# A change to a kernel

A Trainium2 kernel in raw Bass. Each change is traced through the code before it is run; then its result is given, and at the end why.

## The inputs

From the reference program:

~~~python
D_MODEL = 1024
BATCH = 1
SEQ = 256
DEPTH = 2
DEC_BATCH = 1
DEC_SEQ = 64
PAST_LEN = 512
CHUNK = 64
N_EVEN = (DEPTH + 1) // 2
N_ODD = DEPTH // 2
EPS = 1e-6
A_HEADS = 8
A_HEAD_DIM = 64
A_W = A_HEADS * A_HEAD_DIM
IDX_HEADS = 4
IDX_DIM = 64
TOPK_MAX = 256
Q_BLOCK = 64
N_BUCKETS = 32
MAX_DISTANCE = 128
B_HEADS = 4
B_KEY_DIM = 64
B_VAL_DIM = 128
B_KW = B_HEADS * B_KEY_DIM
B_VW = B_HEADS * B_VAL_DIM
B_GATE_RANK = 16
B_GATE_TAU = 16.0
C_HEADS = 8
C_HEAD_DIM = 128
C_W = C_HEADS * C_HEAD_DIM
CONV_WIDTH = 4
CONV_CH = 3 * C_W
D_FF = 2816
EVEN_SIZES = (A_W, A_W, A_W, IDX_HEADS * IDX_DIM, IDX_DIM, IDX_HEADS, B_KW, B_KW, B_VW, B_VW, B_GATE_RANK)
EVEN_IN = 3 * A_W + IDX_HEADS * IDX_DIM + IDX_DIM + IDX_HEADS + 2 * B_KW + 2 * B_VW + B_GATE_RANK
ODD_SIZES = (CONV_CH, C_W, C_HEADS, C_HEADS)
ODD_IN = CONV_CH + C_W + 2 * C_HEADS
kernel_name = 'streaming_dsa_gla_gdn_macaron_step'
~~~

The reference program's inputs, by name, type and shape:

~~~text
x_prompt: float32 [1, 256, 1024]
x_sample: float32 [1, 64, 1024]
cache_attn_k: float32 [1, 1, 512, 8, 64]
cache_attn_v: float32 [1, 1, 512, 8, 64]
cache_idx_k: float32 [1, 1, 512, 64]
state_gla: float32 [1, 1, 4, 64, 128]
state_delta: float32 [1, 1, 8, 128, 128]
state_conv: float32 [1, 1, 3, 3072]
ffn_norm: float32 [2, 2, 1024]
ffn_w_gate: float32 [2, 2, 1024, 2816]
ffn_w_up: float32 [2, 2, 1024, 2816]
ffn_w_down: float32 [2, 2, 2816, 1024]
mix_norm: float32 [2, 1024]
ev_w_in: float32 [1, 1024, 3412]
ev_q_norm: float32 [1, 64]
ev_k_norm: float32 [1, 64]
rel_bias: float32 [32, 8]
ev_gate_w2: float32 [1, 16, 256]
ev_gate_b2: float32 [1, 256]
ev_gla_norm: float32 [1, 128]
ev_w_out: float32 [1, 1024, 1024]
od_w_in: float32 [1, 1024, 4112]
od_conv_w: float32 [1, 4, 3072]
od_a_log: float32 [1, 8]
od_dt_bias: float32 [1, 8]
od_norm: float32 [1, 128]
od_w_out: float32 [1, 1024, 1024]
~~~

## The kernel

This version passes the check below. Parts that the changes do not touch are left out, as marked.

~~~python
from contextlib import ExitStack
import concourse.bass as bass
from concourse import mybir
ALU = mybir.AluOpType
ACT = mybir.ActivationFunctionType
F32 = mybir.dt.float32
F32R = mybir.dt.float32r
AX = mybir.AxisListType.X
P = 128
D = 1024
KT = D // P
TP, TS = 256, 64
T = TP + TS
# ... lines 14 to 16 left out
NCH = T // CH
# ... lines 18 to 20 left out
EPS = 1e-6
# ... lines 22 to 25 left out
A_H, A_D, A_PAIRS = 8, 64, 4
# ... lines 27 to 31 left out
C_H, C_D, C_PAIRS = 8, 128, 4
N_BUCKETS, MAX_DIST = 32, 128
# ... lines 34 to 45 left out
T_QI, T_KI, T_AB, T_Q, T_K, T_QB, T_KB, T_VB, T_V, T_RB = 0, 2, 3, 4, 8, 12, 14, 16, 20, 24
N_EV = 2 * len(EV_LOADS)
OD_TILES = list(range(8, 16)) + list(range(0, 8)) + list(range(16, 32))
N_OD = len(OD_TILES)
GU_FFN = [0, 22 + 14, 22 + 14 + 22, 22 + 14 + 22 + 22 + 16]
GU_EV = 22
# ... lines 52 to 57 stand in the diff
def bucket_runs():
    def bucket(rel):
        n, half = abs(rel), N_BUCKETS // 2
        exact = half // 2
        if n >= exact:
            j = max(j for j in range(half - exact + 1) if n ** exact >= exact ** exact * (MAX_DIST // exact) ** j)
            n = min(half - 1, exact + j)
        return n + (half if rel > 0 else 0)
# ... lines 66 to 73 left out
def build(nc, I, O):
    with ExitStack() as ctx:
# ... lines 76 to 93 left out
        xT, _ = place("xT", KT, T)
# ... lines 95 to 102 left out
        rs, _ = place("rs", 1280)
# ... lines 104 to 110 left out
        def bank(b, n=512, at=0):
            return PS[:, b * 512 + at:b * 512 + at + n]
        def banks(b, m, n):
            return PS[:, b * 512:(b + m) * 512].rearrange("p (a c) -> p a c", a=m)[:, :, 0:n]
        def view(t, at, *dims):
            n = 1
            for d in dims:
                n *= d
            flat = t[:, at:at + n]
            if len(dims) == 1:
                return flat
            names = "abcd"[:len(dims)]
            return flat.rearrange(f"p ({' '.join(names)}) -> p {' '.join(names)}",
                                  **{n_: d for n_, d in zip(names, dims)})
        act = view(RA, 0, FT, T)
        squares = view(RA, 0, KT, T)
# ... lines 127 to 142 left out
        square = view(RB, n, T); n += T
# ... lines 144 to 193 left out
        Dm = view(RB, n, NCH, C_PAIRS, P); n += 2560
# ... lines 195 to 200 left out
        colG = view(RB, n, 2, NCH, C_PAIRS); n += 40
        egc = view(RB, n, NCH, C_PAIRS); n += 20
        ncol = view(RB, n, NCH, C_PAIRS); n += 20
        bhalf = view(RB, n, NCH, C_PAIRS); n += 20
        klc = view(RB, n, NCH, C_PAIRS); n += 20
# ... lines 206 to 209 left out
        cv = view(RB, n, 3, C_PAIRS, NCH, P); n += 24 * T
# ... lines 211 to 213 left out
        uT = view(RB, n, NCH, C_PAIRS, P); n += 2560
        At = view(RB, n, NCH, C_PAIRS, P); n += 2560
        Kl = view(RB, n, NCH, C_PAIRS, P); n += 2560
        lm_at = n
        Lm = view(RB, n, NCH, C_PAIRS, P); n += 2560
        Vb = Lm
        assert n <= high_at, n
        tT = view(RA, 0, NCH, C_PAIRS, P)
        yT = view(RA, 2560, NCH, C_PAIRS, P)
        vnew = view(RA, 5120, C_PAIRS, 2, P)
        Rr = view(RA, 6144, C_PAIRS, P)
# ... lines 225 to 236 left out
        tanh_g = view(rs, 0, 2, T)
        gated = view(rs, 640, 2, T)
# ... lines 239 to 263 left out
        sq_done, total_ready, norm_sum, norm_recip, norm_rstd, h_ready = (sem(s) for s in (
            "sq_done", "total_ready", "norm_sum", "norm_recip", "norm_rstd", "h_ready"))
        consts = sem("consts")
        params_in, x_in, caches_in, small_in, out_sem = (sem(s) for s in (
            "params_in", "x_in", "caches_in", "small_in", "out_sem"))
# ... lines 269 to 314 left out
                if DN_FFN[f] <= n < DN_FFN[f] + KT:
                    return lo_done, halves_before(f, FT + n - DN_FFN[f] + 1)
            return dn_done, n + 1
        X_FFN = [0, 16, 24, 40]
        X_EV, X_OD = 8, 32
# ... lines 320 to 326 stand in the diff
        s = {k: sem("ev_" + k) for k in names.split()}
        names = ("evac ab_in ab_pe conv th silu zero_v masks g1 g2 g_rows col_pe cols_ready row_pe "
                 "row_used dexp sq sum recip rstd kq_ready kk_pe kk_used kt_evac vt_pe "
                 "vt_evac t1 u1_pe u1_evac bm y_pe y_evac t_pe u_pe t_upd u_upd cs_pe cs_evac eg qe ks_pe r_ready "
                 "vn_pe vn_evac o_pe s_pe s_upd osq osum orecip orstd osp zt og states ds_in gexp spread")
# ... lines 332 to 334 left out
        def _(sp):
            def load_gu(n):
                if n >= 2:
                    sp.wait_ge(*gu_free(n - 2))
                for dst, src in gu_source(n):
                    sp.dma_start(dst, src).then_inc(gu_loaded[n % 2], 16)
            def load_dn(n):
                if n >= 2:
                    sp.wait_ge(*dn_free(n - 2))
                dst, src = dn_source(n)
                sp.dma_start(dst, src).then_inc(dn_loaded[n % 2], 16)
            def ffn(f, following):
                wg, wu = ffn_w(I["ffn_w_gate"], f), ffn_w(I["ffn_w_up"], f)
                with sp.Fori(1, FT // 2) as i:
                    for slot in range(2):
                        sp.wait_ge(lo_done, halves_before(f, slot - 1) + 4 * i)
                        for j, w in enumerate((wg, wu)):
                            dst = gu[:, slot, j * 1024:(j + 1) * 1024].rearrange("p (k c) -> p k c", k=KT)
                            sp.dma_start(dst, w[:, :, bass.ds(256 * i + P * slot, P)]).then_inc(gu_loaded[slot], 16)
# ... lines 354 to 359 left out
                with sp.Fori(1, KT // 2) as i:
                    for slot in range(2):
                        sp.wait_ge(lo_done, halves_before(f, FT + slot - 1) + 4 * i)
                        sp.dma_start(dn[:, slot, :].rearrange("p (k c) -> p k c", k=FT),
                                     wd[:, :, bass.ds(256 * i + P * slot, P)]).then_inc(dn_loaded[slot], 16)
# ... lines 365 to 370 stand in the diff
            sp.dma_start(ipn, I["cache_idx_k"][0, 0].rearrange("(t p) d -> p t d", p=P)).then_inc(caches_in, 16)
            sp.dma_start(Sg5,
                         I["state_gla"][0, 0].rearrange("(a b) d e -> a (b d) e", b=2).rearrange("a q e -> q a e")).then_inc(caches_in, 16)
            sp.dma_start(w2[0:B_RANK, :], I["ev_gate_w2"][0]).then_inc(caches_in, 16)
            ffn(0, GU_EV)
# ... lines 376 to 379 left out
            sp.wait_ge(gu_done, GU_EV + len(EV_LOADS))
# ... lines 381 to 385 left out
            sp.wait_ge(x_upd, X_FFN[1] + 2)
            sp.wait_ge(out_sem, 16 * 8)
            sp.dma_start(Sd[:, 1, :, :], I["state_delta"][0, 0].rearrange("h d e -> d h e")).then_inc(o["ds_in"], 16)
            ffn(2, GU_OD)
            sp.wait_ge(x_upd, X_OD + 2)
            for at, c0, width in ((0, 4 * D, 16), (16, 4 * D, 16), (32, 4 * D + C_H, C_H)):
                sp.dma_start(wab[:, :, at:at + width],
# ... lines 393 to 397 left out
            sp.wait_ge(gu_done, GU_OD + 16)
# ... lines 399 to 404 left out
        def _(pe):
            mm, tr = pe.matmul, pe.transpose
            def prologue():
                pe.wait_ge(consts, 1)
                pe.wait_ge(x_in, 32)
                for i in range(3):
                    rows = P if i < 2 else TS
                    for half in range(2):
                        for k in range(4):
                            ins = tr(bank(2 * i + half)[:, k * P:k * P + rows],
                                     xnat[0:rows, i, (4 * half + k) * P:(4 * half + k + 1) * P], ident[0:rows, 0:rows])
                        ins.then_inc(pro_pe, 1)
                pe.wait_ge(params_in, 16 * 11)
                tr(bank(6)[:, 0:54], rs[0:54, 0:P], ident[0:54, 0:54])
                tr(bank(6)[:, 54:150], rs[0:96, P:2 * P], ident[0:96, 0:96])
                tr(bank(6)[:, 150:222], rs[0:72, 2 * P:3 * P], ident[0:72, 0:72]).then_inc(pro_pe, 1)
            def norm(r):
                if r == 0:
                    pe.wait_ge(pro_evac, 7)
                    for k in range(KT):
                        if k % 2 == 0:
                            pe.wait_ge(sq_done, k // 2 + 1)
                        ins = mm(bank(6, T), ones[:, :], squares[:, k, :], start=(k == 0), stop=(k == KT - 1))
# ... lines 428 to 495 left out
            def even():
# ... lines 497 to 507 left out
                for l in range(len(EV_LOADS)):
# ... lines 509 to 513 left out
                    if l == 5:
                        combine_x()
                    if l == 6:
                        raw_scores_y()
                    if l == 7:
                        combine_y()
# ... lines 520 to 527 stand in the diff
                attention()
                pe.wait_ge(s["ob_ready"], 4)
                pe.wait_ge(s["pv_evac"], 5)
                project_out(DN_EV, X_EV)
            def key_token_rows():
                pe.wait_ge(s["ev_evac"], T_KI + 1)
# ... lines 534 to 549 left out
            def combine_x():
                pe.wait_ge(s["raw_used"], 1)
                pe.wait_ge(s["dwi_ready"], 1)
# ... lines 553 to 561 left out
            def combine_y():
                pe.wait_ge(s["raw_used"], 2)
                pe.wait_ge(s["comb_used"], 1)
                weigh(4, bank(7)[CH:P, :], lambda p: rYS[:, p, 0:512])
                weigh(4, bank(4)[CH:P, 0:64], lambda p: rYS[:, p, 512:NK_S])
                weigh(1, bank(4)[0:CH, 128:256], lambda p: rY1[:, p, :], s["comb"])
            def head_sums(squared, free, n_free, done):
                pe.wait_ge(free, n_free)
                for p in range(4):
                    pe.wait_ge(squared, p + 1)
# ... lines 572 to 578 stand in the diff
            def token_rows():
                pe.wait_ge(s["ev_evac"], N_EV)
                pe.wait_ge(s["k_ready"], 4)
                pe.wait_ge(s["gate_used"], 1)
                for name, first, src, done in (("v", 0, T_V, s["vtr"]), ("k", 4, T_K, s["ktr"])):
                    for i in range(3):
# ... lines 585 to 589 left out
            def gla():
                pe.wait_ge(s["q_ready"], 8)
# ... lines 592 to 686 left out
                values(3)
                scores(4)
                turn(4)
                values(4)
            def odd():
                for l in range(16):
# ... lines 693 to 712 stand in the diff
                value_rows((4,))
                recurrence()
                pe.wait_ge(o["og"], NCH)
                project_out(DN_OD, X_OD)
            def gates():
                pe.wait_ge(o["ab_in"], 48)
# ... lines 719 to 730 left out
            def gate_rows(half):
                if half == 0:
                    pe.wait_ge(o["cols_ready"], 1)
                else:
                    pe.wait_ge(o["row_used"], 1)
                    pe.wait_ge(o["eg"], 1)
                for h in range(4):
                    ins = mm(bank(4 + h, T), ident[0:C_H, 4 * half + h:4 * half + h + 1].to_broadcast([C_H, P]),
                             growv(2)[0:C_H, :], start=True, stop=True)
                ins.then_inc(o["row_pe"], 1)
# ... lines 741 to 747 stand in the diff
                             start=True, stop=True)
                ins.then_inc(o["sum"], 1)
            def key_rstd(g):
                pe.wait_ge(o["rstd"], g + 1)
                if g:
                    pe.wait_ge(o["kq_ready"], g)
                for u in range(10):
                    ins = mm(PS[:, 2048 + u * P:2048 + (u + 1) * P], hcol[:, g, u:u + 1].to_broadcast([P, P]),
                             ident[:, :], start=True, stop=True)
                ins.then_inc(o["spread"], 1)
# ... lines 758 to 761 left out
            def key_products():
                pe.wait_ge(o["kq_ready"], 4)
                for c in range(NCH):
# ... lines 765 to 767 left out
                    for p in range(C_PAIRS):
# ... lines 769 to 772 left out
            def first_inverse():
                for c in range(NCH):
                    pe.wait_ge(o["t1"], c + 1)
                    if c == 0:
                        pe.wait_ge(o["kt_evac"], NCH)
                    else:
                        pe.wait_ge(o["u1_evac"], c)
                    for p in range(C_PAIRS):
                        ins = tr(bank(7)[:, p * P:(p + 1) * P], tT[:, c, p, :], ident[:, :])
                    ins.then_inc(o["u1_pe"], 1)
            def double_inverse(level):
                def y(c):
# ... lines 785 to 790 left out
                    for p in range(C_PAIRS):
                        ins = mm(bank(4 + m % 2)[:, p * P:(p + 1) * P], Dm[:, c, p, :], uT[:, c, p, :], start=True, stop=True)
                    ins.then_inc(o["y_pe"], 1)
                def tu(c):
# ... lines 795 to 798 left out
                    if level < 4:
                        if m:
                            pe.wait_ge(o["t_upd"], m)
                        for p in range(C_PAIRS):
# ... lines 803 to 806 left out
                    for p in range(C_PAIRS):
                        ins = mm(bank(7)[:, p * P:(p + 1) * P], tT[:, c, p, :], yT[:, c, p, :], start=True, stop=True)
                    ins.then_inc(o["u_pe"], 1)
                if level == 0:
                    pe.wait_ge(o["u1_evac"], NCH)
# ... lines 812 to 817 left out
            def value_rows(chunks):
                for c in chunks:
# ... lines 820 to 824 left out
                    for p in range(C_PAIRS):
                        ins = tr(bank(c % 4)[:, p * P:(p + 1) * P], cv[:, 2, p, c, :], ident[:, :])
                    ins.then_inc(o["vt_pe"], 1)
            def out_sums(n_):
                pe.wait_ge(o["osq"], n_ + 1)
                for p in range(C_PAIRS):
# ... lines 831 to 833 left out
            def out_rstd(n_):
# ... lines 835 to 837 left out
                for p in range(C_PAIRS):
# ... lines 839 to 841 left out
            def recurrence():
                pe.wait_ge(o["u_upd"], 5 * NCH)
                pe.wait_ge(o["vt_evac"], NCH)
                pe.wait_ge(o["qe"], C_PAIRS)
# ... lines 846 to 848 left out
                for n_, c in enumerate(CHUNK_ORDER):
# ... lines 850 to 854 left out
                    for p in range(C_PAIRS):
# ... lines 856 to 863 left out
                    for p in range(C_PAIRS):
                        ins = mm(bank(1)[:, p * P:(p + 1) * P], uT[:, c, p, :], Rr[:, p, :], start=True, stop=True)
# ... lines 866 to 869 left out
                    for p in range(C_PAIRS):
# ... lines 871 to 877 left out
                    for p in range(C_PAIRS):
# ... lines 879 to 895 left out
            def epilogue():
                pe.wait_ge(x_upd, X_FFN[3] + 2 + KT)
                for i in range(3):
                    rows = P if i < 2 else TS
                    for half in range(2):
                        for k in range(4):
                            ins = tr(bank(2 * i + half)[0:rows, k * P:(k + 1) * P],
                                     xT[:, 4 * half + k, i * P:i * P + rows], ident[:, :])
# ... lines 904 to 914 left out
        def _(sc):
            act_ = sc.activation
            steps = [0]
            def link(ins):
                steps[0] += 1
                ins.then_inc(act_step, 1)
                sc.wait_ge(act_step, steps[0])
            def copy(out, in_, scale=1.0):
                return act_(out, in_, ACT.Copy, scale=scale)
            def prologue():
# ... lines 925 to 930 left out
                for r0, r1, at, src in rows:
                    sc.dma_start(rs[r0:r1, at:at + P], src).then_inc(params_in, 16)
                for row, name in ((C_QN, "ev_q_norm"), (C_KN, "ev_k_norm")):
                    for par in range(2):
                        sc.dma_start(rs[row:row + 1, par * A_D:(par + 1) * A_D], I[name]).then_inc(params_in, 16)
# ... lines 936 to 939 left out
                for i in range(3):
                    n_ = P if i < 2 else TS
                    for half in range(2):
                        sc.wait_ge(pro_pe, 2 * i + half + 1)
                        copy(xT[:, 4 * half:4 * half + 4, i * P:i * P + n_],
                             bank(2 * i + half).rearrange("p (k c) -> p k c", k=4)[:, :, 0:n_]).then_inc(pro_evac, 1)
                sc.wait_ge(pro_pe, 7)
                copy(cols[:, 0:222], bank(6, 222)).then_inc(pro_evac, 1)
            def root(r):
                sc.wait_ge(norm_recip, r + 1)
                act_(rstd, rstd, ACT.Sqrt).then_inc(norm_rstd, 1)
            def split_gate_up(f, slot, c, i):
# ... lines 952 to 965 left out
                for j in range(2):
                    copy(w_parts[:, slot, 0, j * 1024:(j + 1) * 1024], gu[:, slot, j * 1024:(j + 1) * 1024])\
                        .then_inc(hi_done, 1)
            def split_down(f, slot, m, i):
# ... lines 970 to 975 left out
                for j in range(2):
                    w = slice(j * FT * P // 2, (j + 1) * FT * P // 2)
                    copy(w_parts[:, slot, 0, w], dn[:, slot, w]).then_inc(hi_done, 1)
            def split_mix(n, t):
# ... lines 980 to 984 left out
                for half in range(2):
                    if t >= 2 and half == 0:
# ... lines 987 to 989 left out
                    copy(w_mix[:, j, 0, half * 512:(half + 1) * 512].rearrange("p (k c) -> p k c", k=4),
                         raw[:, 4 * half:4 * half + 4, :]).then_inc(mix_hi, 1)
            def h_high(r, h32):
                for k in range(KT):
                    sc.wait_ge(h_made, KT * (r // 3) + k + 1)
                    copy(h_hi[:, k, :], h32[:, k, :]).then_inc(h_hi_done, 1)
            def ffn(f, gain, x_base):
                def tanh(slot, c, i):
                    sc.wait_ge(scaled, FT * f + 1 + c + 2 * i)
# ... lines 999 to 1009 stand in the diff
                with sc.Fori(0, FT // 2 - 1) as i:
                    split_gate_up(f, 0, 2, i)
                    tanh(1, 1, i)
                    split_gate_up(f, 1, 3, i)
                    tanh(0, 2, i)
# ... lines 1015 to 1022 left out
            def even():
                split_mix(GU_EV, 0)
                split_mix(GU_EV, 1)
                for p in range(A_PAIRS):
                    sc.wait_ge(s["kct_pe"], p + 1)
                    copy(kcT[:, p, :], bank(p)).then_inc(s["kct_evac"], 1)
                sc.wait_ge(s["kct_pe"], 5)
                copy(kiT[0:IDX_D, TP:TP + PAST], bank(7)[0:IDX_D, :])
                copy(kiT[IDX_D:P, TP:TP + PAST], bank(7)[0:IDX_D, :]).then_inc(s["kct_evac"], 1)
                root(NORM_EV)
                h_high(NORM_EV, h32_even)
                for l, tiles in enumerate(EV_LOADS):
                    for j, done in ((0, gu_half), (1, gu_done)):
# ... lines 1036 to 1039 left out
                        if T_VB <= t < T_VB + 4:
                            dst = vbx[:, (t - T_VB) // 2, :, (t % 2) * CH:(t % 2 + 1) * CH]
                            copy(dst, bank(t % 4, T).rearrange("p (c t) -> p c t", t=CH)).then_inc(s["ev_evac"], 1)
                        else:
                            copy(pr[0:w, t, :], bank(t % 4, T)[0:w, :]).then_inc(s["ev_evac"], 1)
# ... lines 1045 to 1049 left out
                    if l == 5:
                        for p in range(4):
                            sc.wait_ge(s["ev_evac"], T_Q + p + 1)
                            act_(sqE[:, p, :], pr[:, T_Q + p, :], ACT.Square).then_inc(s["qsq"], 1)
# ... lines 1054 to 1059 left out
                    if l == 9:
                        sc.wait_ge(s["qsum"], 1)
                        for p in range(4):
                            act_(sqE[:, p, :], pr[:, T_K + p, :], ACT.Square).then_inc(s["ksq"], 1)
                        sc.wait_ge(s["qk_recip"], 1)
                        act_(rs[:, 0:4 * T], rs[:, 0:4 * T], ACT.Sqrt).then_inc(s["qk_rstd"], 1)
                    if l == 11:
                        sc.wait_ge(s["qk_recip"], 2)
                        act_(rs[:, 0:4 * T], rs[:, 0:4 * T], ACT.Sqrt).then_inc(s["qk_rstd"], 1)
                sc.wait_ge(s["g_neg"], 1)
                link(act_(gx2, gx2, ACT.Exp))
                act_(gx2, gx2, ACT.Ln, bias=1.0).then_inc(s["g_ln"], 1)
                for name, dst, first in (("v", vtok, 0), ("k", ktok, 4)):
                    for i in range(3):
                        n_ = P if i < 2 else TS
                        sc.wait_ge(s[name + "tr"], i + 1)
                        copy(dst[0:n_, i, :], bank(first + i)[0:n_, :]).then_inc(s[name + "tok_evac"], 1)
# ... lines 1077 to 1084 left out
                copy(vp, PS[:, 0:1280].rearrange("p (u e) -> p u e", e=P)).then_inc(s["vp_evac"], 1)
                sc.wait_ge(s["kl_pe"], 1)
                copy(kl_bd, PS[:, 1536:2816].rearrange("p (a c e) -> p a c e", a=2, e=P)).then_inc(s["kl_evac"], 1)
                sc.wait_ge(s["go_pe"], 1)
                for p in range(B_PAIRS):
                    copy(oT[:, 4 + 2 * p:6 + 2 * p, :].rearrange("p a (c t) -> p c a t", t=CH),
# ... lines 1091 to 1093 left out
                act_(sqE, oT[:, 4:8, :], ACT.Square).then_inc(s["gsq"], 1)
# ... lines 1095 to 1097 left out
                act_(rs[:, 0:4 * T], rs[:, 0:4 * T], ACT.Sqrt).then_inc(s["grstd"], 1)
# ... lines 1099 to 1104 left out
                def turned(b):
# ... lines 1106 to 1109 left out
                    for kt, bk in enumerate([[4], [5], [4, 5], [4, 5], [5, 6, 7, 0, 1]][b]):
                        w = min(P, nk - kt * P)
                        ins = copy(pT[0:w, pt_slot(b) + kt, :], bank(bk)[0:w, :])
# ... lines 1113 to 1124 left out
            def odd():
                def tile_out(t):
# ... lines 1127 to 1130 left out
                    if t < 24:
                        if t >= 4:
                            sc.wait_ge(o["conv"], t - 3)
                        copy(qp[:, t % 4, 3:259], bank(t % 4, TP))
                        copy(qp[:, t % 4, 262:326], bank(t % 4)[:, TP:T]).then_inc(o["evac"], 1)
                    else:
                        copy(zT[:, t - 24, :], bank(t % 4, T)).then_inc(o["evac"], 1)
# ... lines 1138 to 1142 left out
                def square(g):
                    sc.wait_ge(o["silu"], 4 * g + 4)
                    if g:
                        sc.wait_ge(o["sum"], g)
                    act_(sq4, group(g), ACT.Square).then_inc(o["sq"], 1)
                def root(g):
                    sc.wait_ge(o["recip"], g + 1)
                    act_(hcol[:, g, :], hcol[:, g, :], ACT.Sqrt).then_inc(o["rstd"], 1)
# ... lines 1151 to 1154 left out
                    act_(growv(3)[0:C_H, :], growv(3)[0:C_H, :], ACT.Exp)
                    link(act_(growv(1)[0:C_H, :], growv(1)[0:C_H, :], ACT.Exp))
                    act_(growv(1)[0:C_H, :], growv(1)[0:C_H, :], ACT.Ln, bias=1.0).then_inc(o["g2"], 1)
                for t in range(N_OD):
                    tile_out(t)
                    if t == 1:
# ... lines 1161 to 1204 stand in the diff
                        sc.wait_ge(o["y_pe"], m + 1)
                        if level:
                            sc.wait_ge(o["u_pe"], m - NCH + 1)
                        copy(yT[:, c, :, :], bank(4 + m % 2).rearrange("p (a c) -> p a c", a=4)).then_inc(o["y_evac"], 1)
                sc.wait_ge(o["bm"], 25)
                for c in range(NCH):
                    sc.wait_ge(o["vt_pe"], c + 1)
                    for p in range(C_PAIRS):
                        ins = copy(Vb[:, c, p, :], bank(c % 4)[:, p * P:(p + 1) * P], bhalf[:, c, p:p + 1])
# ... lines 1214 to 1219 left out
                for n_, c in enumerate(CHUNK_ORDER):
# ... lines 1221 to 1223 left out
                    for par in range(2):
                        h = slice(par * CH, (par + 1) * CH)
                        ins = copy(vnew[h, :, par, :], bank(1)[h, :].rearrange("p (a e) -> p a e", a=4))
# ... lines 1227 to 1231 left out
                    copy(oT[:, :, c * CH:(c + 1) * CH], bank(2).rearrange("p (h t) -> p h t", t=CH))
                    act_(sqO, bank(2), ACT.Square).then_inc(o["osq"], 1)
                root_out(NCH - 1)
                sc.wait_ge(o["cs_pe"], 1)
                copy(csr[0:6, 0:2048], PS[0:6, 0:2048])
                copy(csr[0:6, 2048:3072], PS[0:6, 3072:4096]).then_inc(o["cs_evac"], 1)
            def epilogue():
                for i in range(3):
                    n_ = P if i < 2 else TS
                    for half in range(2):
                        sc.wait_ge(pro_pe, 7 + 2 * i + half + 1)
                        copy(ytok[0:n_, i, half * 512:(half + 1) * 512], bank(2 * i + half)[0:n_, :])\
# ... lines 1244 to 1253 left out
            root(NORM_OD)
# ... lines 1255 to 1260 left out
        def _(ve):
            tt, ts, stt, cp = ve.tensor_tensor, ve.tensor_scalar, ve.scalar_tensor_tensor, ve.tensor_copy
            steps = [0]
            def link(ins):
                steps[0] += 1
                ins.then_inc(dve_step, 1)
                ve.wait_ge(dve_step, steps[0])
            def mean_square_recip(r):
                ve.wait_ge(norm_sum, r + 1)
                link(ts(rstd, bank(6, T), 1.0 / D, EPS, ALU.mult, ALU.add))
                ve.reciprocal(rstd, rstd).then_inc(norm_recip, 1)
                ve.wait_ge(norm_rstd, r + 1)
            def norm(r, gain, h32, h_lo_):
                mean_square_recip(r)
                for k in range(KT + 1):
                    if k < KT:
                        stt(h32[:, k, :], xT[:, k, :], cols[:, gain + k:gain + k + 1], rstd, ALU.mult, ALU.mult)\
# ... lines 1278 to 1282 left out
            def split(f, raw, slot, c, i):
                for j in range(2):
                    half = raw[:, slot, j * raw.shape[2] // 2:(j + 1) * raw.shape[2] // 2]
                    w = slice(j * raw.shape[2] // 2, (j + 1) * raw.shape[2] // 2)
                    ve.wait_ge(hi_done, halves_before(f, c) + 1 + j + 4 * i)
                    tt(w_parts[:, slot, 1, w], half, w_parts[:, slot, 0, w].bitcast(F32), ALU.subtract).then_inc(lo_done, 1)
            def ffn(f, gain):
                act_hi_32 = act_hi[:, :].bitcast(F32)
                mids = (2 * FT + KT) * f
                def activate(slot, c, i):
# ... lines 1293 to 1297 left out
                    stt(gated[:, slot, :], tanh_g[:, slot, :], 1.0, gated[:, slot, :], ALU.add, ALU.mult)\
# ... lines 1299 to 1307 left out
                def residual(slot, m, i):
# ... lines 1309 to 1312 left out
                    stt(xm, tanh_g[:, slot, :], 0.25, xm, ALU.mult, ALU.add).then_inc(x_upd, 1)
                xf = xT[:, :, :].rearrange("p k t -> p (k t)")
                for k in range(KT):
                    ve.wait_ge(h_hi_done, KT * NORM_FFN[f] + k + 1)
                    stt(h_lo[:, k, :], xT[:, k, :], cols[:, gain + k:gain + k + 1], h_hi[:, k, :].bitcast(F32),
# ... lines 1318 to 1338 left out
            def residual(base_dn):
                for m in range(KT):
                    ve.wait_ge((dn_half, dn_done)[m % 2], half_count(base_dn, m))
                    tt(xT[:, m, :], bank(4 + m % 2, T), xT[:, m, :], ALU.add).then_inc(x_upd, 1)
# ... lines 1343 to 1346 left out
            def even():
# ... lines 1348 to 1370 left out
                tt(dwi, istk.unsqueeze(1).to_broadcast([P, 10, CH]),
                   wcol.rearrange("p c a -> p (c a)").unsqueeze(2).to_broadcast([P, 10, CH]), ALU.mult)\
                    .then_inc(s["dwi_ready"], 1)
# ... lines 1374 to 1377 left out
                def penalty(pen, work):
                    ts(pen[0:CH, :], work, TAKEN, -BIG, ALU.not_equal, ALU.mult)
                    return ts(pen[CH:P, :], work, TAKEN, -BIG, ALU.not_equal, ALU.mult)
# ... lines 1381 to 1384 left out
                cp(workX[0:CH, 0:192], bank(7)[0:CH, 0:192]).then_inc(s["comb_used"], 1)
                ve.wait_ge(s["comb_used"], 1)
# ... lines 1387 to 1390 left out
                cp(workY[CH:P, 0:512], bank(7)[CH:P, :])
                cp(workY[CH:P, 512:NK_S], bank(4)[CH:P, 0:64])
                cp(workY[0:CH, 0:128], bank(4)[0:CH, 128:256]).then_inc(s["comb_used"], 1)
                ve.wait_ge(s["comb_used"], 2)
                take8(workY, TOP_P // 8)
# ... lines 1396 to 1402 stand in the diff
                take8(workY, left // 2)
                ve.wait_ge(s["qk_rstd"], 1)
                ve.wait_ge(s["zero"], 2)
                for p in range(A_PAIRS):
                    for par in range(2):
                        h = slice(par * A_D, (par + 1) * A_D)
                        ins = stt(qbd[h, :, p, par * CH:(par + 1) * CH],
                                  pr[h, T_Q + p, :].rearrange("p (c t) -> p c t", t=CH), cols[h, C_QN:C_QN + 1],
                                  rs[h, p * T:(p + 1) * T].rearrange("p (c t) -> p c t", t=CH), ALU.mult, ALU.mult)
                        ins.then_inc(s["q_ready"], 1)
                ve.wait_ge(s["q_ready"], 8)
                head_rstd(s["ksum"], 2)
                take8(workY, left - left // 2)
                link(penalty(penS, workY[CH:P, :]))
                ve.wait_ge(s["qk_rstd"], 2)
                for p in range(A_PAIRS):
                    stt(pr[:, T_K + p, :], pr[:, T_K + p, :], cols[:, C_KN:C_KN + 1], rs[:, p * T:(p + 1) * T],
                        ALU.mult, ALU.mult).then_inc(s["k_ready"], 1)
                ve.wait_ge(s["gate_pe"], 1)
                for j in range(2):
                    ins = ts(gx[:, j, :], bank(4 + j, T), cols[:, C_B2 + j:C_B2 + j + 1], None, ALU.add)
                ins.then_inc(s["gate_used"], 1)
                ve.wait_ge(s["gate_used"], 1)
                stt(gx2, gx, -1.0, gx, ALU.mult, ALU.min).then_inc(s["g_neg"], 1)
                ve.wait_ge(s["g_ln"], 1)
                link(stt(gx, gx, 0.0, gx2, ALU.min, ALU.subtract))
                for p in range(B_PAIRS):
                    for c in range(NCH):
                        w = slice(c * CH, (c + 1) * CH)
                        ins = ve.tensor_tensor_scan(gB[:, p, w], ones[:, 0:CH], gx[:, p, w], 0.0, ALU.mult, ALU.add)
# ... lines 1433 to 1460 left out
                for c in (4, 0, 1, 2, 3):
                    src, dst = (5, 6) if c == 4 else (c, c + 1)
                    for p in range(B_PAIRS):
                        u = p * NCH + c
                        ins = stt(Sg(dst)[:, p, :], Sg(src)[:, p, :], es[:, p, c:c + 1], PS[:, u * P:(u + 1) * P],
                                  ALU.mult, ALU.add)
# ... lines 1467 to 1470 left out
                link(ts(view(rs, 0, 4, T), banks(0, 4, T), 1.0 / B_V, EPS, ALU.mult, ALU.add))
                ve.reciprocal(rs[:, 0:4 * T], rs[:, 0:4 * T]).then_inc(s["grecip"], 1)
# ... lines 1473 to 1475 left out
                stt(th, th, 1.0, pr[:, T_RB:T_RB + 4, :].rearrange("p a b -> p (a b)"), ALU.add, ALU.mult)
                link(stt(oT[:, 4:8, :], oT[:, 4:8, :], cols[:, C_GLA:C_GLA + 1], view(rs, 0, 4, T), ALU.mult, ALU.mult))
# ... lines 1478 to 1480 left out
                def logits(b):
# ... lines 1482 to 1488 left out
                    if b < 4:
# ... lines 1490 to 1492 left out
                        ins = stt(L, src, A_D ** -0.5, biasT[:, :, k0:NK_S], ALU.mult, ALU.add)
                    else:
                        nk = NK_S
                        stt(L[:, :, 0:512], PS[:, 0:2048].rearrange("p (a c) -> p a c", a=4), A_D ** -0.5,
                            biasT[:, :, 0:512], ALU.mult, ALU.add)
                        ins = stt(L[:, :, 512:NK_S], bank(4, 256).rearrange("p (a c) -> p a c", a=4), A_D ** -0.5,
                                  biasT[:, :, 512:NK_S], ALU.mult, ALU.add)
                    ins.then_inc(s["l_done"], 1)
                    ve.wait_ge(s["l_done"], b + 1)
                    if b:
                        pen = (None, pen1, pen2, pen3, penS)[b]
                        link(tt(L, L, pen.unsqueeze(1).to_broadcast([P, A_PAIRS, nk]), ALU.add))
                    link(ve.tensor_reduce(mx[:, b, 0, :], L, AX, ALU.max))
                    ts(mx[:, b, 1, :], mx[:, b, 0, :], -1.0, None, ALU.mult).then_inc(s["nmx"], 1)
# ... lines 1507 to 1512 left out
                def heads_out(b):
                    ve.wait_ge(s["pv_pe"], b + 1)
                    for par in range(2):
                        h = slice(par * A_D, (par + 1) * A_D)
# ... lines 1517 to 1538 left out
            def odd():
# ... lines 1540 to 1543 left out
                ts(g[3], bank(4, T)[32:32 + C_H, :], -80.0, -1.0, ALU.max, ALU.mult)
                link(ts(g[0], bank(4, T)[0:C_H, :], cols[0:C_H, 223:224], None, ALU.add))
                stt(g[1], g[0], -1.0, g[0], ALU.mult, ALU.min).then_inc(o["g1"], 1)
                ve.wait_ge(o["g2"], 1)
                link(ts(g[3], g[3], 1.0, None, ALU.add))
                ve.reciprocal(g[3], g[3])
                link(stt(g[0], g[0], 0.0, g[1], ALU.max, ALU.add))
                link(ts(g[0], g[0], cols[0:C_H, 224:225], -1.0, ALU.mult, ALU.mult))
                for c in range(NCH):
                    w = slice(c * CH, (c + 1) * CH)
                    ins = ve.tensor_tensor_scan(g[2][:, w], ones[0:C_H, 0:CH], g[0][:, w], 0.0, ALU.mult, ALU.add)
                ins.then_inc(o["g_rows"], 1)
                def conv(t):
# ... lines 1557 to 1563 left out
                    link(ts(c_, buf[:, 0:323], cols[:, C_CONV + tile_:C_CONV + tile_ + 1], None, ALU.mult))
                    for j in range(1, 4):
                        at = C_CONV + 24 * j + tile_
                        ins = stt(c_, buf[:, j:j + 323], cols[:, at:at + 1], c_, ALU.mult, ALU.add)
# ... lines 1568 to 1570 left out
                def silu(t):
# ... lines 1572 to 1574 left out
                    for c0, c1, at in ((0, 4, 0), (4, 5, TP + 3)):
                        ins = stt(dst[:, c0:c1, :], th2[:, t % 2, at:at + CH * (c1 - c0)].rearrange("p (c t) -> p c t", t=CH),
                                  1.0, cring[:, t % 4, at:at + CH * (c1 - c0)].rearrange("p (c t) -> p c t", t=CH),
                                  ALU.add, ALU.mult)
                    ins.then_inc(o["silu"], 1)
                def columns():
                    ve.wait_ge(o["col_pe"], 1)
                    for par in range(2):
                        ins = cp(colG[par * CH:(par + 1) * CH, :, :, :].rearrange("p w c a -> p (w c) a"),
                                 bank(6, 80)[0:CH, :].rearrange("p (u h) -> p u h", h=8)[:, :, par:8:2])
                    ins.then_inc(o["cols_ready"], 1)
# ... lines 1586 to 1592 stand in the diff
                       banks(4, 4, T).rearrange("p h (c t) -> p h c t", t=CH)[:, :, :, CH - 1])
                    for pp in range(2):
                        p = 2 * half + pp
                        for c in range(NCH):
                            row = banks(4 + 2 * pp, 2, T)[:, :, c * CH:(c + 1) * CH]
                            for dst, mask in ((At, maskI), (Dm, maskS)):
                                ins = stt(dst[:, c, p, :].rearrange("p (a t) -> p a t", a=2), row, colG[:, 0, c, p:p + 1],
                                          mask.rearrange("p (a t) -> p a t", a=2), ALU.subtract, ALU.add)
                    if half == 1:
# ... lines 1602 to 1607 left out
                def head_rstd(g_):
                    ve.wait_ge(o["sum"], g_ + 1)
                    link(ts(hcol[:, g_, :], bank(7)[:, 10 * g_:10 * g_ + 10], 0.25, EPS, ALU.mult, ALU.add))
                    ve.reciprocal(hcol[:, g_, :], hcol[:, g_, :]).then_inc(o["recip"], 1)
                def unit_heads(g_):
                    ve.wait_ge(o["spread"], g_ + 1)
                    scale = 0.5 if g_ < 2 else 0.5 * C_D ** -0.5
                    c_ = group(g_)
                    stt(c_, c_, scale, PS[:, 2048:2048 + 4 * T], ALU.mult, ALU.mult).then_inc(o["kq_ready"], 1)
                    ve.wait_ge(o["kq_ready"], g_ + 1)
                for t in range(24):
# ... lines 1619 to 1646 stand in the diff
                for c in range(NCH):
                    ve.wait_ge(o["kk_pe"], c + 1)
                    for p in range(C_PAIRS):
                        ins = stt(Lm[:, c, p, :], bank(4)[:, p * P:(p + 1) * P], colG[:, 1, c, p:p + 1], Dm[:, c, p, :],
                                  ALU.mult, ALU.mult)
                    ins.then_inc(o["kk_used"], 1)
                    tt(At[:, c, :, :], bank(5).rearrange("p (a c) -> p a c", a=4), At[:, c, :, :], ALU.mult)\
                        .then_inc(o["kk_used"], 1)
                ve.wait_ge(o["eg"], 2)
                for p in range(C_PAIRS):
                    c_ = cv[:, 0, p, :, :].rearrange("p c (a t) -> p c a t", a=2)
                    tt(c_, c_, expG[:, 2 * p:2 * p + 2, :].rearrange("p a (c t) -> p c a t", t=CH), ALU.mult)\
                        .then_inc(o["qe"], 1)
                for c in range(NCH):
                    ve.wait_ge(o["kk_used"], 2 * NCH)
                    link(tt(tT[:, c, :, :], Lm[:, c, :, :], lev[:, 0:1, :].to_broadcast([P, C_PAIRS, P]), ALU.mult))
                    tt(tT[:, c, :, :], ident[:, :].unsqueeze(1).to_broadcast([P, C_PAIRS, P]), tT[:, c, :, :],
                       ALU.subtract).then_inc(o["t1"], 1)
                for level in range(5):
                    for c in range(NCH):
                        m = level * NCH + c
                        ve.wait_ge(o["u_pe"], m + 1)
                        if level == 0:
                            ve.wait_ge(o["t1"], NCH)
                            ve.wait_ge(o["u1_evac"], NCH)
# ... lines 1672 to 1675 left out
                        tt(uT[:, c, :, :], uT[:, c, :, :], bank(7).rearrange("p (a c) -> p a c", a=4), ALU.subtract)\
                            .then_inc(o["u_upd"], 1)
                def out_norm(n_):
                    ve.wait_ge(o["osum"], n_ + 1)
                    link(ts(ocol[:, n_, :], bank(7)[:, 4 * n_:4 * n_ + 4], 1.0 / C_D, EPS, ALU.mult, ALU.add))
# ... lines 1681 to 1688 left out
                for n_, c in enumerate(CHUNK_ORDER):
# ... lines 1690 to 1693 left out
                    for p in range(C_PAIRS):
                        ins = stt(Rr[:, p, :], bank(0)[:, p * P:(p + 1) * P], ncol[:, c, p:p + 1], Vb[:, c, p, :],
                                  ALU.mult, ALU.add)
# ... lines 1697 to 1702 left out
                    for h in range(C_H):
                        ins = stt(state_after(c)[:, h, :], state_before(c)[:, h, :], es8[:, h, c:c + 1],
                                  bank(3 + h // 4)[:, (h % 4) * P:(h % 4 + 1) * P], ALU.mult, ALU.add)
                    ins.then_inc(o["s_upd"], 1)
                    if n_ == 0:
                        ve.wait_ge(o["zt"], 1)
                        link(stt(zth, zth, 1.0, zT, ALU.add, ALU.mult))
# ... lines 1710 to 1727 left out
        def _(po):
            steps = [0]
            def link(ins):
                steps[0] += 1
                ins.then_inc(pool_step, 1)
                po.wait_ge(pool_step, steps[0])
# ... lines 1734 to 1763 left out
            def squares_of(r, x_base):
                for k in range(KT):
                    po.wait_ge(x_upd, x_base - KT + k + 3)
                    if k:
                        link(po.tensor_tensor(square, xT[:, k, :], xT[:, k, :], ALU.mult))
                        ins = po.tensor_tensor(total, total, square, ALU.add)
                    else:
                        ins = po.tensor_tensor(total, xT[:, k, :], xT[:, k, :], ALU.mult)
# ... lines 1772 to 1774 left out
            def split_mix(n, t):
                j = t % 2
                raw = gu[:, n % 2, :].rearrange("p (k c) -> p k c", k=KT)[:, :, j * P:(j + 1) * P]
                for half in range(2):
                    w = slice(half * 512, (half + 1) * 512)
                    po.wait_ge(mix_hi, mix_halves(n) + 2 * j + half + 1)
                    po.tensor_tensor(w_mix[:, j, 1, w].rearrange("p (k c) -> p k c", k=4),
                                     raw[:, 4 * half:4 * half + 4, :],
# ... lines 1783 to 1837 left out
            for level in range(5):
                for c in range(NCH):
# ... lines 1840 to 1844 left out
                    po.tensor_tensor(Dm[:, c, :, :], Lm[:, c, :, :],
                                     lev[:, level + 1:level + 2, :].to_broadcast([P, C_PAIRS, P]), ALU.mult)\
# ... lines 1847 to 1879 left out
~~~

## The check

Each version is built for the chip and then run in the instruction-level simulator with its race detector on. The run must end, and the outputs must be finite and agree with the reference within bounds. A version can fail by a data race, a semaphore race, a deadlock, NaN or inf, wrong values, a read of memory that it has not written, or a refusal by the build. The simulator fills memory that was never written with NaN and refuses most reads of bytes that still belong to an earlier tile.

## Change 1, to the kernel above

~~~diff
--- before.py
+++ after.py
@@ -52,6 +52,7 @@
 GU_OD = 80
 DN_FFN = [0, 12, 20, 32]
 DN_EV, DN_OD = 8, 28
+SUMS_AFTER, RSTD_AFTER = (6, 7, 9, 10), (8, 9, 11, 12)
 CHUNK_ORDER = (0, 4, 1, 2, 3)
 N_GU = 118
 N_DN = 40
@@ -320,7 +321,7 @@
         NORM_FFN = [0, 2, 3, 5]
         NORM_EV, NORM_OD = 1, 4
         names = ("ev_evac kct_pe kct_evac kw_pe kw_evac idx_prep raw raw_used comb "
-                 "comb_used dwi_ready qsq ksq qsum ksum qk_recip qk_rstd q_ready k_ready gate_pe gate_used g_neg "
+                 "comb_used qk_read dwi_ready qsq ksq qsum ksum qk_recip qk_rstd q_ready k_ready gate_pe gate_used g_neg "
                  "g_ln g_args g_exps bds_ready zero ktr ktok_evac vtr vtok_evac ga_pe abd_ready vp_pe vp_evac "
                  "kl_pe kl_evac su_pe sg_ready go_pe go_evac gsq gsum grecip grstd sil_t ob_ready qk_pe l_done nmx "
                  "exps_done p_ready pt_pe pt_evac pv_pe pv_evac bias_out bias_in")
@@ -365,6 +366,7 @@
             sp.dma_start(xnat[:, 0:2, :], I["x_prompt"][0].rearrange("(i p) d -> p i d", p=P)).then_inc(x_in, 16)
             sp.dma_start(xnat[0:TS, 2, :], I["x_sample"][0]).then_inc(x_in, 16)
             load_gu(0)
+            sp.wait_ge(params_in, 16 * 11)
             load_gu(1)
             sp.dma_start(kcn, I["cache_attn_k"][0, 0].rearrange("(t p) h d -> p t (h d)", p=P)).then_inc(caches_in, 16)
             sp.dma_start(vcache, I["cache_attn_v"][0, 0].rearrange("(t p) h d -> p t (h d)", p=P)).then_inc(caches_in, 16)
@@ -520,8 +522,8 @@
                     if l == 8:
                         head_sums(s["qsq"], s["comb_used"], 2, s["qsum"])
                     if l == 9:
-                        head_sums(s["ksq"], s["qk_recip"], 1, s["ksum"])
-                    if l == 10:
+                        head_sums(s["ksq"], s["qk_read"], 1, s["ksum"])
+                    if l == 12:
                         gate()
                 token_rows()
                 gla()
@@ -572,7 +574,7 @@
                     ins = mm(bank(4 + p, T), halves[:, :], sqE[:, p, :], start=True, stop=True)
                 ins.then_inc(done, 1)
             def gate():
-                pe.wait_ge(s["qk_recip"], 2)
+                pe.wait_ge(s["qk_read"], 2)
                 for j in range(2):
                     ins = mm(bank(4 + j, T), w2[0:B_RANK, j * P:(j + 1) * P], pr[0:B_RANK, T_AB, :], start=True, stop=True)
                 ins.then_inc(s["gate_pe"], 1)
@@ -693,20 +695,19 @@
                     project_in(GU_OD + l, 2 * l, h_lo_odd, o["evac"])
                     if l == 0:
                         gates()
-                    if l == 1:
+                    if l == 2:
                         gate_columns()
-                    if l == 2:
+                    if l == 3:
                         gate_rows(0)
-                    if l == 3:
+                    if l == 5:
                         gate_rows(1)
-                    if l in (5, 6, 8, 9):
-                        key_sums((5, 6, 8, 9).index(l))
-                    if l in (7, 8, 10, 11):
-                        key_rstd((7, 8, 10, 11).index(l))
-                    if l == 12:
+                    if l in SUMS_AFTER:
+                        key_sums(SUMS_AFTER.index(l))
+                    if l in RSTD_AFTER:
+                        key_rstd(RSTD_AFTER.index(l))
+                    if l == 13:
                         key_products()
-                    if l == 14:
-                        first_inverse()
+                first_inverse()
                 value_rows(range(4))
                 for level in range(5):
                     double_inverse(level)
@@ -741,7 +742,8 @@
             def key_sums(g):
                 if g == 0:
                     pe.wait_ge(o["row_used"], 2)
-                    pe.wait_ge(o["eg"], 2)
+                else:
+                    pe.wait_ge(o["recip"], g)
                 pe.wait_ge(o["sq"], g + 1)
                 for u in range(10):
                     ins = mm(bank(7)[:, 10 * g + u:10 * g + u + 1], sq4[:, u * P:(u + 1) * P], ones[:, 0:1],
@@ -999,11 +1001,12 @@
                     act_(tanh_g[:, slot, :], gated[:, slot, :], ACT.Tanh, scale=0.5).then_inc(tanh_done, 1)
                 if f == 0:
                     sc.wait_ge(pro_evac, 7)
-                    for j in range(4):
-                        act_(squares[:, 2 * j:2 * j + 2, :], xT[:, 2 * j:2 * j + 2, :], ACT.Square).then_inc(sq_done, 1)
                 sc.wait_ge(x_upd, x_base + 2)
                 for k in range(KT):
                     copy(h_hi[:, k, :], xT[:, k, :], cols[:, gain + k:gain + k + 1]).then_inc(h_hi_done, 1)
+                if f == 0:
+                    for j in range(4):
+                        act_(squares[:, 2 * j:2 * j + 2, :], xT[:, 2 * j:2 * j + 2, :], ACT.Square).then_inc(sq_done, 1)
                 split_gate_up(f, 1, 1, 0)
                 root(NORM_FFN[f])
                 tanh(0, 0, 0)
@@ -1161,44 +1164,33 @@
                         gates()
                     if t and t <= 24:
                         silu_tanh(t - 1)
-                    if t == 3:
+                    if t == 6:
                         sc.wait_ge(o["cols_ready"], 1)
                         act_(egc, colG[:, 0, :, :], ACT.Exp).then_inc(o["gexp"], 1)
-                    if t in (6, 8):
-                        half = t // 2 - 3
+                    if t in (8, 12):
+                        half = t // 4 - 2
                         sc.wait_ge(o["row_pe"], half + 1)
                         act_(expG[:, 4 * half:4 * half + 4, :], banks(4, 4, T), ACT.Exp).then_inc(o["eg"], 1)
-                    if t == 9:
+                    if t == 14:
                         sc.wait_ge(o["row_used"], 2)
                         act_(es8, gl, ACT.Exp)
                         act_(klc, klc, ACT.Exp)
                         act_(Dm, Dm, ACT.Exp, scale=-1.0)
                         act_(At, At, ACT.Exp).then_inc(o["dexp"], 1)
-                    if t == 11:
-                        square(0)
-                    if t == 13:
-                        root(0)
-                        square(1)
-                    if t == 15:
-                        root(1)
-                    if t == 17:
-                        square(2)
-                    if t == 19:
-                        root(2)
-                        square(3)
-                    if t == 21:
-                        root(3)
-                    if t == 25:
+                    if t in (9, 14, 16, 20):
+                        square((9, 14, 16, 20).index(t))
+                    if t in (15, 17, 21, 23):
+                        root((15, 17, 21, 23).index(t))
+                    if t == 28:
                         for c in range(NCH):
                             sc.wait_ge(o["kk_pe"], c + 1)
                             for p in range(C_PAIRS):
                                 ins = copy(Kl[:, c, p, :], bank(6)[:, p * P:(p + 1) * P], klc[:, c, p:p + 1])
                             ins.then_inc(o["kt_evac"], 1)
-                    if t == 29:
-                        sc.wait_ge(o["qe"], C_PAIRS)
-                        for c in range(NCH):
-                            sc.wait_ge(o["u1_pe"], c + 1)
-                            copy(uT[:, c, :, :], bank(7).rearrange("p (a c) -> p a c", a=4)).then_inc(o["u1_evac"], 1)
+                sc.wait_ge(o["qe"], C_PAIRS)
+                for c in range(NCH):
+                    sc.wait_ge(o["u1_pe"], c + 1)
+                    copy(uT[:, c, :, :], bank(7).rearrange("p (a c) -> p a c", a=4)).then_inc(o["u1_evac"], 1)
                 for level in range(5):
                     for c in range(NCH):
                         m = level * NCH + c
@@ -1396,7 +1388,8 @@
                 penalty(pen1, workY[0:CH, 0:128])
                 def head_rstd(summed, n_):
                     ve.wait_ge(summed, 1)
-                    link(ts(view(rs, 0, 4, T), banks(4, 4, T), 1.0 / A_D, EPS, ALU.mult, ALU.add))
+                    ts(view(rs, 0, 4, T), banks(4, 4, T), 1.0 / A_D, EPS, ALU.mult, ALU.add).then_inc(s["qk_read"], 1)
+                    ve.wait_ge(s["qk_read"], n_)
                     ve.reciprocal(rs[:, 0:4 * T], rs[:, 0:4 * T]).then_inc(s["qk_recip"], 1)
                 left = TOP_S // 8 - TOP_P // 8
                 head_rstd(s["qsum"], 1)
@@ -1586,7 +1579,7 @@
                     ve.wait_ge(o["cols_ready"], 1)
                     ts(bhalf, colG[:, 1, :, :], 0.5, None, ALU.mult)
                 def differences(half):
-                    ve.wait_ge(o["row_pe"], half + 1)
+                    ve.wait_ge(o["eg"], half + 1)
                     if half == 0:
                         ve.wait_ge(o["masks"], 1)
                     cp(gl[:, 4 * half:4 * half + 4, :],
@@ -1619,28 +1612,18 @@
                     conv(t)
                     if t:
                         silu(t - 1)
-                    if t == 2:
+                    if t == 5:
                         columns()
-                    if t == 4:
+                    if t == 8:
                         differences(0)
-                    if t == 6:
+                    if t == 12:
                         differences(1)
-                    if t == 12:
-                        head_rstd(0)
-                    if t == 14:
-                        head_rstd(1)
-                    if t == 16:
-                        unit_heads(0)
-                    if t == 18:
-                        unit_heads(1)
-                        head_rstd(2)
-                    if t == 20:
-                        head_rstd(3)
-                    if t == 22:
-                        unit_heads(2)
-                    if t == 23:
-                        unit_heads(3)
+                    if t in (14, 16, 20, 22):
+                        head_rstd((14, 16, 20, 22).index(t))
+                    if t in (18, 20, 23):
+                        unit_heads((18, 20, 23).index(t))
                 silu(23)
+                unit_heads(3)
                 ve.wait_ge(o["gexp"], 1)
                 stt(ncol, egc, -1.0, colG[:, 1, :, :], ALU.mult, ALU.mult)
                 ve.wait_ge(o["dexp"], 1)
~~~

### Trace

1. Hunks in order.
 - New tuples `SUMS_AFTER = (6, 7, 9, 10)` and `RSTD_AFTER = (8, 9, 11, 12)`.
 - New semaphore `qk_read`.
 - SP waits `params_in` 176 before `load_gu(1)`.
 - PE even: `head_sums(ksq)` and `gate` wait `qk_read`; `gate` moves from l 10 to 12.
 - PE odd: `gate_columns`, `gate_rows`, `key_sums`, `key_rstd` and `key_products` move to later tiles; `first_inverse` leaves the loop.
 - `key_sums`: the wait on `eg` 2 goes; a wait on `recip` g comes in for g > 0.
 - ACT ffn: the `squares` block moves after `h_hi`.
 - ACT odd: every trip number is altered; `Kl` goes from t 25 to t 28; `u1_evac` leaves the loop.
 - DVE: `head_rstd` (even) increments `qk_read`; `differences` waits `eg`; trips are altered; `unit_heads(3)` moves behind the loop.

2. SP: can the `params_in` wait stop the queue? The transfers come from ACT's prologue (`sc.dma_start(...).then_inc(params_in, 16)`), and PE already waits `16 * 11`. SP's `x_in` loads are issued before the new wait, so ACT's transpose copies can still proceed.

3. Even layer. `link(ts(...))` becomes `ts(...).then_inc(s["qk_read"], 1)` plus `ve.wait_ge(s["qk_read"], n_)` with n_ = 1, 2. The reciprocal still follows the completed write of `rs`. PE's `head_sums` overwrites banks 4 to 7 once `qk_read` is 1, which fires when DVE's read of those banks has completed. `sqE` is rewritten only after `qsum`. `gate` at l 12 needs `qk_read` 2, from a DVE step that needs `ksum` of l 9. GU_FFN's `22 + 14` gives 14 loads, so trip 12 exists. `gate_pe` is still waited for before DVE reads banks 4 and 5.

4. ffn(0): the squares now come after the `h_hi` copies. PE's norm waits `sq_done`, which still arrives; `root` still follows. The `h_hi` copies wait `x_upd` 2, whose producer for f = 0 is not printed, and nothing printed ties it to `sq_done`. The placement of `h_hi` against `squares` is left out.

5. Odd layer, rules for the hand run. PE's `project_in(GU_OD + l, 2 * l, ...)` makes tiles 2l and 2l+1, so 16 trips give 32 tiles. ACT's `tile_out(t)` copies `bank(t % 4, T)` of tile t, so trip t of ACT cannot pass before PE trip l = t // 2 has made it. DVE `conv(t)` needs ACT's evacuation t, and ACT in turn waits `conv` t-3.

6. Gates. PE l 2 gives `col_pe`; DVE t 5 gives `cols_ready`; ACT t 6 waits for it. Tiles 6 and 7 come from l 3 before `gate_rows(0)`, so nothing is circular. `gate_rows(0)` after l 3 feeds ACT t 8 (`row_pe` 1, `eg` 1). DVE t 8 then runs `differences(0)`. `gate_rows(1)` after l 5 waits `row_used` 1 and `eg` 1; tiles 10 and 11 are already made and DVE t 8 needs only tile 8. ACT t 12 needs `row_pe` 2, and DVE t 12 needs `eg` 2.

7. Do ACT and DVE still meet in banks 4 to 7? `differences` now starts only after `eg` half + 1, so ACT's read of those banks is complete. This also replaces the removed `eg` 2 in `key_sums(0)`: `row_used` 2 comes after `differences(1)`, which waited `eg` 2.

8. Sums.
 - l 6: `key_sums(0)` needs `row_used` 2 (DVE t 12) and `sq` 1 (ACT t 9, `silu` 4).
 - l 7: `key_sums(1)` needs `recip` 1 (DVE t 14, tile 14 made by l 7) and `sq` 2 (ACT t 14).
 - l 8: `key_rstd(0)` needs `rstd` 1 (ACT t 15).
 - l 9: `key_sums(2)` needs `recip` 2 (DVE t 16) and `sq` 3 (ACT t 16); `key_rstd(1)` needs `rstd` 2 (ACT t 17) and `kq_ready` 1 (DVE t 18, tile 18 made by l 9).
 - l 10: `recip` 3 (DVE t 20) and `sq` 4 (ACT t 20), tile 20 made.
 - l 11: `rstd` 3 (ACT t 21), `kq_ready` 2 (DVE t 20).
 - l 12: `rstd` 4 (ACT t 23), `kq_ready` 3 (DVE t 23).
 Every trip asked for uses tiles already made. The bank 7 write of sum g follows `recip` g, after DVE's read of sum g-1. The new time of `square(0)` relies on where `sq4` lies, which is not printed.

9. Key products, l 13. Tiles 26 and 27 exist. `kq_ready` 4 comes from `unit_heads(3)`, which needs `spread` 4 from l 12 and `silu(23)`, fed by ACT t 24: met. The chunk loop then runs c = 0 to 4 with one `kk_pe` increment per chunk. ACT reads `bank(6)[:, p * P:(p + 1) * P]` for every c, with no c in the address, after `kk_pe` c+1. All five chunks therefore pass through the same 2 KiB bank 6.

10. Who frees bank 6? Only ACT's `kt_evac` increments, now under `if t == 28`. That test stands behind `tile_out(28)` in the trip. Tile 28 is made by `project_in` at l 14, which PE issues after all of `key_products()`. To write chunk 1 into bank 6, PE must have `kt_evac` 1. ACT must have tile 28 first. PE stands in l 13, ACT in t 28. Before the change the pair was l 12 with t 25, whose tile 25 belongs to l 12, so it closed there; t 27 is the last trip that l 13 feeds.

11. Might PE not wait for `kt_evac` between chunks? Its lines 765 to 767 are left out. Without such a wait, chunk 1's write would race ACT's read of chunk 0 in bank 6, a bank conflict by the Trainium skill's PSUM page, and the passing version would have had that too. ACT's per-chunk `kk_pe` counts and `kt_evac` increments fit a handshake per chunk. DVE's `kk_used` does not help, since DVE reads only banks 4 and 5.

12. The tail: `first_inverse` after l 15 matches the `u1_evac` loop after ACT's tiles; `qe` needs `kk_used` and `eg` 2. That pairing is coherent, but is reached only past step 10.

13. Weighing. The gates, sums and rstd moves close. The `Kl` copy at t 28 against `key_products` at l 13 makes a cycle independent of timing: PE awaits `kt_evac` 1, ACT awaits tile 28. An unseen element is the PE wait on `kt_evac`, which the single bank 6 requires. The forecast is a deadlock in the odd layer.

Verdict before the run: it deadlocks (chance of passing: 6 in 100).

### Result

The version deadlocked.

~~~text
DeadlockException: Deadlock detected!
simulate(): machine quiescent with 71 timeline(s) still parked — deadlock:
  core 0 I-376: parked on SemWait { wait: SyncWait { sync_type: semaphore, id: 119, ant_name: Some("mix_lo"), wait_mode: sem_ge_imm, wait_value: Some(120), wait_reg: None }, receive_overhead_ns: 0 }
  core 0 I-4161: parked on SemWait { wait: SyncWait { sync_type: semaphore, id: 220, ant_name: Some("od_kt_evac"), wait_mode: sem_ge_imm, wait_value: Some(1), wait_reg: None }, receive_overhead_ns: 29 }
  core 0 I-6727: parked on SemWait { wait: SyncWait { sync_type: semaphore, id: 120, ant_name: Some("mix_half"), wait_mode: sem_ge_imm, wait_value: Some(57), wait_reg: None }, receive_overhead_ns: 8 }
[cut]
~~~

## Trying a fix

Step 10 found it. `od_kt_evac` 1 is the wait it gives PE; `mix_half` 57 is likely ACT's for tile 28, and `mix_lo` 120 likely a downstream wait. The message is cut. `Kl` needs the last trip that l 13 feeds, 27.

~~~diff
--- before.py
+++ after.py
@@ -1182,5 +1182,5 @@
                     if t in (15, 17, 21, 23):
                         root((15, 17, 21, 23).index(t))
-                    if t == 28:
+                    if t == 27:
                         for c in range(NCH):
                             sc.wait_ge(o["kk_pe"], c + 1)
~~~

PE makes tile 27 before `key_products()`, so ACT passes `tile_out(27)` and can supply each `kt_evac`. `kq_ready` 4 needs only ACT t 24 and `spread` 4 from l 12; `dexp` comes at t 14. No count changes. The remaining risk is a race the deadlock hid, in what runs behind `key_products()`. The other trips close by count, so a pass is more likely than not. Chance of passing: 85 in 100.

The patched version passed the check.

The pass confirms that moving the `Kl` copy to t 27 removes the cycle; the patched version was not run on a chip. It cures the fault with no added wait and gives up one trip of the move from t 25 to t 28. "`Kl` needs the last trip that l 13 feeds, 27" is too strong: 27 is the latest, and t 26 would likely do. The readings of `mix_half` and `mix_lo` rest on left-out lines.

## Why change 1 failed

The rule comes from the code: two in-order queues stop for good when each stands at a wait whose increment lies behind the other's. By the Trainium skill's page on hangs, unsatisfiable waits hang a kernel, so a chip would hang too. Before the change, `t == 25` kept the copies behind a tile that PE had made in l 12, just before `key_products()`.

The trace in hindsight. The forecast of the trace was right, and for the real cause. Step 10 decided it, on step 9's single bank 6 and step 5's tile count.

One false detail, in step 1: "every trip number is altered"; the trips `if t and t <= 24:` and `if t == 1:` stand unchanged.

Step 11 inferred the PE wait on `kt_evac` from left-out lines; the message settles it at value 1, since the wait in `first_inverse()` is for `NCH`. Step 4 left the placement of `h_hi` against `squares` in memory open, and step 8 left `sq4`'s place open; the patched version keeps both changes in order and passes, so the simulator found no fault there.

To carry over. When a producer's call or its consumer's trip moves in pipelined loops, recompute which tile the consumer's trip needs first and check that the producer issues it before the point where it waits for that consumer.
